# A change to a kernel

A Trainium2 kernel in Tile. Each change is traced through the code before it is run; then its result is given, and at the end why.

## The inputs

From the reference program:

~~~python
D_MODEL = 1024
BATCH = 1
SEQ = 1024
DEPTH = 2
GRID_W = 64
CTX_LEN = 256
EPS = 1e-6
D_FF = 4 * D_MODEL
D_FOURIER = D_MODEL // 2
FOURIER_GROUPS = 4
FOURIER_CH = D_FOURIER // FOURIER_GROUPS
D_SSM = D_MODEL - D_FOURIER
SSM_GROUP = 16
SSM_GROUPS = D_SSM // SSM_GROUP
SSM_STATE = 64
DT_MIN = 0.001
DT_MAX = 0.1
DA_HEAD_DIM = 64
DA_V_DIM = 2 * DA_HEAD_DIM
DA_HEADS = D_MODEL // DA_V_DIM
ROPE_THETA = 10000.0
Q_BLOCK = 128
N_EVEN = (DEPTH + 1) // 2
N_ODD = DEPTH // 2
kernel_name = "hybrid_fourier_s5_diffattn_prefix_dit"
F32 = jnp.float32
_first_inputs = setup_inputs
_narrow_inputs = setup_inputs
~~~

The reference program's inputs, by name, type and shape:

~~~text
x: float32 [1, 1024, 1024]
c: float32 [1, 1024]
ctx: float32 [1, 256, 1024]
c_ctx: float32 [1024]
norm1_g: float32 [2, 1024]
norm2_g: float32 [2, 1024]
ada_w: float32 [2, 1024, 6144]
ada_b: float32 [2, 6144]
mlp_w1: float32 [2, 1024, 4096]
mlp_w2: float32 [2, 4096, 1024]
ev_w_in: float32 [1, 1024, 1024]
ev_w_out: float32 [1, 1024, 1024]
ssm_a_re: float32 [1, 2, 32, 64]
ssm_a_im: float32 [1, 2, 32, 64]
ssm_log_dt: float32 [1, 2, 32]
ssm_b_re: float32 [1, 2, 32, 64, 16]
ssm_b_im: float32 [1, 2, 32, 64, 16]
ssm_c_re: float32 [1, 2, 32, 16, 64]
ssm_c_im: float32 [1, 2, 32, 16, 64]
ssm_d: float32 [1, 512]
ssm_w_glu: float32 [1, 512, 512]
ssm_b_glu: float32 [1, 512]
od_w_in: float32 [1, 1024, 3072]
od_w_out: float32 [1, 1024, 1024]
od_q_norm: float32 [1, 64]
od_k_norm: float32 [1, 64]
od_lambda: float32 [1, 4, 64]
od_head_norm: float32 [1, 128]
~~~

## The kernel

This version passes the check below. Parts that the changes do not touch are left out, as marked.

~~~python
import math
import numpy as np
import concourse.bass as bass
import concourse.tile as tile
from concourse import mybir
from concourse.masks import make_identity
F32 = mybir.dt.float32
F32R = mybir.dt.float32r
I32 = mybir.dt.int32
AF = mybir.ActivationFunctionType
ALU = mybir.AluOpType
AX = mybir.AxisListType
D = 1024
SEQ = 1024
CTX = 256
NTOK = SEQ + CTX
DFF = 4096
EPS = 1e-6
NH = 8
NC = 161
# ... lines 21 to 27 left out
    for _ in range(3):
# ... lines 29 to 34 left out
LAT = [(0, 512), (512, 512)]
ALL = [(0, 512), (512, 512), (1024, 256)]
MIX = [(0, 512), (1024, 256), (512, 512)]
# ... lines 38 to 40 left out
    def v(self, *shape, p=(0, 128), o=0):
        n = int(np.prod(shape))
        a = self.t[p[0]:p[1], o:o + n]
        if len(shape) > 1:
            names = "abcdefg"[:len(shape)]
            a = a.rearrange("p (%s) -> p %s" % (" ".join(names), " ".join(names)),
                            **{c: s for c, s in zip(names[1:], shape[1:])})
        return a
    def raw(self, off, dims, p=(0, 128)):
# ... lines 50 to 52 left out
    def free(self):
        self.pool.release()
class Ring:
    def __init__(self, pool, name, bufs, n, dt):
        self.pool, self.name, self.n, self.dt, self.bufs, self.i = pool, name, n, dt, bufs, 0
    def next(self, dt=None):
        self.i += 1
        return Buf(self.pool.tile([128, self.n], dt or self.dt, name=f"{self.name}_{self.i}", tag="t"), self.n)
    def v(self, *shape, **kw):
        return self.next().v(*shape, **kw)
    def free(self):
        self.pool.release()
# ... lines 65 to 67 left out
    def v(self, *shape):
        return self.places.pop(0)
# ... lines 70 to 72 left out
    def v(self, *shape):
        r = self.rings[self.i // self.k % len(self.rings)]
        self.i += 1
        return r.v(*shape)
def Turn(buf, n, o=0):
# ... lines 78 to 80 left out
        return buf.v(1024, o=o + 1024 * i[0])
# ... lines 82 to 93 left out
        self.k, self.src, self.raw, self.tiles, self.held = k, [], {}, {}, {}
        self.nl = self.ns = self.ng = self.nd = 0
        self.limit, self.pieces, self.eng = None, 1, ("a", "p")
        self.extra, self.depth, self.turn = [], 2, 0
    def add(self, ap, ring="W"):
        self.src.append((ap, ring))
    def load(self):
        if self.nl < min(len(self.src), self.limit or len(self.src)):
            self.turn = (self.turn + 1) % (3 + len(self.extra))
            v = self.k.R.v(1024) if self.turn < 3 else self.extra[self.turn - 3]
            self.k.nc.sync.dma_start(out=v, in_=self.src[self.nl][0])
            self.raw[self.nl] = v
            self.nl += 1
    def ahead(self, elo=None):
        while self.nl < min(self.ns + self.depth, self.limit or len(self.src)):
            self.load()
        while self.ns in self.raw and self.room():
            self.split(elo)
    def room(self):
        ring = self.src[self.ns][1]
        return ring in self.k.wring and self.held.get(ring, 0) < self.k.wring[ring][1]
    def split(self, elo=None):
        for _ in self.parts(self.pieces, elo):
            pass
    def parts(self, n, elo=None):
# ... lines 119 to 125 left out
        self.held[name] = self.held.get(name, 0) + 1
        raw, m = self.raw.pop(i), 1024 // n
        self.tiles[i] = t
# ... lines 129 to 133 left out
    def get(self, *shape):
        i = self.ng
        while self.ns <= i:
            self.split()
        self.ng += 1
        return self.tiles.pop(i).v(2, *shape)
    def done(self, n=1, elo=None):
        for _ in range(n):
            self.held[self.src[self.nd][1]] -= 1
            self.nd += 1
        self.ahead(elo)
class Kern:
    def __init__(self, tc, I, out, dbg=None):
        self.tc, self.nc, self.I, self.out, self.dbg = tc, tc.nc, I, out, dbg or {}
        self.uid = 0
        self.bg, self.small, self.put_off = [], [], False
    def _pool(self, name, bufs, side):
        self.uid += 1
        return self.tc.alloc_tile_pool(name=f"{name}{self.uid}", bufs=bufs,
                                       side={"L": "left", "R": "right"}[side], reuse_waits="tile")
    def buf(self, name, n, r=False, side="L"):
        pool = self._pool(name, 1, side)
        return Buf(pool.tile([128, n], F32R if r else F32, name=f"{name}_{self.uid}", tag="t"), n, pool)
    def ring(self, name, bufs, n, r=False, side="L"):
        pool = self._pool(name, bufs, side)
        return Ring(pool, f"{name}{self.uid}", bufs, n, F32R if r else F32)
# ... lines 160 to 162 left out
    def psum_pool(self):
# ... lines 164 to 166 left out
        self.pp = self.tc.alloc_tile_pool(name=f"psum{self.uid}", bufs=1, space=bass.MemoryType.PSUM,
# ... lines 168 to 170 left out
        self.PS = [self.pp.tile([128, 512], F32, name=f"bank{self.uid}_{i}") for i in range(8)]
# ... lines 172 to 177 left out
        self.PS = [s[:, 512 * i:512 * i + 512] for i in range(3) for s in self.SC] + [self.TB, self.PV]
        self.pos = {}
    def bank(self, *banks):
        i = self.pos.get(banks, 0)
        self.pos[banks] = i + 1
        return self.PS[banks[i % len(banks)]]
    def pb(self):
        return self.bank(*self.spare)
    def later(self, key, gen):
        self.bg.append((key, gen))
    def step(self, n=1):
        for _ in range(n):
            while self.bg:
                try:
                    next(self.bg[0][1])
                    break
                except StopIteration:
                    self.bg.pop(0)
# ... lines 196 to 198 left out
    def flush_norm(self, t0):
        self.finish(("norm", t0))
    def flush(self):
        while self.bg:
            self.step()
    def go(self, gen, n=None):
        while n is None or n > 0:
            try:
                next(gen)
            except StopIteration:
                break
            n = None if n is None else n - 1
# ... lines 211 to 223 left out
        for _ in range(min(n, len(self.small))):
# ... lines 225 to 228 left out
    def tt(self, o, a, b, op):
        self.vec_op(self.nc.vector.tensor_tensor, out=o, in0=a, in1=b, op=op)
    def vcopy(self, o, a):
        self.vec_op(self.nc.vector.tensor_copy, out=o, in_=a)
    def ptt(self, o, a, b, op):
        self.nc.gpsimd.tensor_tensor(out=o, in0=a, in1=b, op=op)
    def stt(self, o, a, s, b, op0, op1):
        self.vec_op(self.nc.vector.scalar_tensor_tensor, out=o, in0=a, scalar=s, in1=b, op0=op0, op1=op1)
    def split(self, src, hi, lo, ehi="a", elo="v"):
        nc = self.nc
        if ehi == "a":
            nc.scalar.copy(hi, src)
        else:
            nc.vector.tensor_copy(hi, src)
        e = nc.vector if elo == "v" else nc.gpsimd
        e.tensor_tensor(out=lo, in0=src, in1=hi.bitcast(F32), op=ALU.subtract)
    def mm3(self, ps, lh, ll, rh, rl, first, last):
        mm = self.nc.tensor.matmul
        mm(ps, lhsT=lh, rhs=rh, start=first, stop=False)
        mm(ps, lhsT=lh, rhs=rl, start=False, stop=False)
        mm(ps, lhsT=ll, rhs=rh, start=False, stop=last)
# ... lines 250 to 255 left out
        for t0, n in LAT:
            yield
            self.nc.sync.dma_start(out=self.xb[t0], in_=self.I["xt"][:, :, t0:t0 + n])
    def xv(self, t0, n):
        b = min(t0 // 512, 2) * 512
        return self.xb[b][:, :, t0 - b:t0 - b + n]
    def rstd_steps(self, ms, y, u):
        steps = [lambda: self.nc.vector.tensor_scalar(out=y.bitcast(I32), in0=ms.bitcast(I32), scalar1=-0.5,
                                                      scalar2=1597463007.0, op0=ALU.mult, op1=ALU.add)]
        for _ in range(3):
# ... lines 266 to 270 left out
        for add in self.square(acc, x, d, n):
            add()
    def square(self, acc, x, d, n):
        m, q = len(acc), acc[d] if d < len(acc) else self.E.v(n)
        self.nc.scalar.activation(out=q, in_=x, func=AF.Square)
        e = self.ptt if (d % m if d < 6 else d < 7) and m > 1 else self.tt
        return [lambda: e(acc[d % m], acc[d % m], q, ALU.add)] if d >= m else []
    def norm_scale(self, acc, n, wait, gap):
        nc, m = self.nc, n // 128
        for _ in range(wait):
            yield
        ps = self.pb()
# ... lines 283 to 295 left out
        for _ in range(gap):
# ... lines 297 to 325 left out
    def norm(self, layer, which, t0, n, acc, wait=1, gap=2, pause=None):
        yield from self.norm_scale(acc, n, wait, gap)
        y, last = self.rs, None
# ... lines 329 to 342 left out
        nc, I = self.nc, self.I
        self.pp = None
        self.psum_std()
        self.spare, self.ready, self.alt = (5, 6), {}, True
        self.keep = []
# ... lines 348 to 366 left out
        self.W, self.R = self.ring("W", 3, 2048, True), self.ring("R", 3, 1024)
        self.E, self.S = self.ring("E", 5, 512), self.ring("S", 6, 32)
        self.wring = {"W": [self.W, 3]}
        self.ws = Stream(self)
# ... lines 371 to 385 left out
    def mod_col(self, layer, j, cond):
        return self.modc[:, layer, cond, j, :]
    def fin_mod(self, layer, j, conds=(0, 1)):
# ... lines 389 to 395 left out
    def ada_dve(self, layer):
        nc, I = self.nc, self.I
        late = None
        def sums(acc, conds):
            ps = self.PS[7]
            for j in range(2):
                for c in conds:
                    nc.tensor.matmul(ps[:, 2 * j + c:2 * j + c + 1], lhsT=acc[:, c, 128 * j:128 * j + 128],
                                     rhs=self.ones[:, 0:1], start=True, stop=True)
        def place(chunk, conds):
            d0 = 2 * chunk % 8
            for c in conds:
                self.tt(self.modc[:, layer, c, chunk // 4, d0:d0 + 2], self.PS[7][:, c:c + 3:2],
                        self.adab[:, layer, 2 * chunk:2 * chunk + 2], ALU.add)
            if chunk % 4 == 3:
                self.fin_mod(layer, chunk // 4, conds)
        for chunk in range(25):
            conds = (0, 1) if chunk < 8 else (0,)
            if chunk < 24:
                acc = self.Y.v(2, 256)
            for kh in range(2):
                if chunk < 24:
                    w = self.R.v(4, 256)
                    nc.sync.dma_start(out=w, in_=I["ada_w"][layer, 512 * kh:512 * kh + 512,
                                                            256 * chunk:256 * chunk + 256]
                                      .rearrange("(k p) c -> p k c", p=128))
                yield
                if late and kh:
                    place(late[0], late[2])
                    late = None
                for k in range(4) if chunk < 24 else ():
                    for c in conds:
                        s = self.cs[:, 4 * kh + k, c:c + 1]
                        if kh + k == 0:
                            self.ts(acc[:, c], w[:, k], s, ALU.mult)
                        else:
                            self.stt(acc[:, c], w[:, k], s, acc[:, c], ALU.mult, ALU.add)
                    if k == 1:
                        yield
                yield
                if late:
                    sums(late[1], late[2])
                yield
            late = (chunk, acc, conds)
    def exp_small(self, o, x, tmp):
        ts, tt, stt = self.ts, self.tt, self.stt
# ... lines 442 to 457 left out
        ts, tt, stt = self.ts, self.tt, self.stt
# ... lines 459 to 461 left out
        first, n = self.cut(n), len(self.small)
# ... lines 463 to 503 left out
    def ada_pe(self, layer, j, slot, ahead, w=None, then=None, per=2):
# ... lines 505 to 536 left out
        nc, tt = self.nc, self.tt
# ... lines 538 to 547 left out
        m, t0, q = sm[3:6]
# ... lines 549 to 579 left out
        bb, tt = self.bbb.v(2, 32, 16), self.tt
# ... lines 581 to 589 left out
    def ssm_w(self, c, T, pool=2):
# ... lines 591 to 624 left out
        ps, mm = self.bank(4), nc.tensor.matmul
# ... lines 626 to 641 left out
    def ssm_v(self, c, d):
        col, tt = d * 16 + 4 * c, self.tt
# ... lines 644 to 649 left out
        V, T = self.Vr.v(2, 4, 16, 8), self.E.v(4, 16, 8)
# ... lines 651 to 664 left out
    def proj_cm(self, w, t0, n, every=8):
        ps = self.bank(0, 1, 2, 3)[:, :n]
        hh, hl = self.hv(t0, n)
# ... lines 668 to 673 left out
        ps = self.bank(0, 1, 2, 3)[:, :n]
        hh, hl = self.hv(t0, n)
# ... lines 676 to 682 left out
        ps, (hh, hl) = [self.bank(0, 1, 2, 3)[:, :n] for _ in w], self.hv(t0, n)
# ... lines 684 to 714 left out
        at = lambda d, i: d * L + 32 * i
        runs = [(0, 33, 32), (33, 161, 161)]
        n = 0
        for lo, hi, end in runs:
# ... lines 719 to 742 left out
        P, M = zp.v(640), zp.v(640, o=640)
        for t0, n in ALL:
# ... lines 745 to 762 left out
        nc, I = self.nc, self.I
# ... lines 764 to 769 left out
        for src, n in tables:
# ... lines 771 to 786 left out
        ps, quad = self.bank(4, 5, 6), (0, 64, 32, 96)
# ... lines 788 to 801 left out
        for job, (name, _, lts, n, t0, m0) in enumerate(jobs):
# ... lines 803 to 843 left out
    def f_mm(self, ps, w, e, t0, n, step=True):
# ... lines 845 to 853 left out
        put = []
# ... lines 855 to 871 left out
    def out_loads(self, u):
        nc, (c, h) = self.nc, divmod(u, 2)
        U, W, M = self.load_u(self.Ur, c, h), self.Wo.v(2, 512), self.Mo.v(4, 128)
# ... lines 875 to 877 left out
    def ssm_out(self, yS):
# ... lines 879 to 884 left out
        def gather(i):
            b = Ho.next()
            for gg, ri in ((0, 0), (0, 1), (1, 0), (1, 1)):
                src = self.xh.raw(16 * ri + i, [[L + 32, 2], [32, NC]], p=(64 * gg, 64 * gg + 64))
# ... lines 889 to 891 left out
        H = [gather(0), gather(1)]
# ... lines 893 to 916 left out
        self.hbufs = [self.buf("hl", 8192, True) for _ in range(2)]
        h0, h1 = self.hbufs
        yS.update({0: h0.v(2, 4, 512), 512: h0.v(2, 4, 512, o=4096), SEQ: h1.v(2, 4, CTX, o=4096)})
        self.yr = self.ring("yt", 2, 8 * NC)
        for c in range(4):
# ... lines 922 to 924 left out
            for t0, n in ALL[2:] + LAT:
                j0 = 33 + t0 // 8 if t0 < SEQ else 0
                src = y[:, :, j0:j0 + n // 8].rearrange("p t c -> p c t")
# ... lines 928 to 932 left out
        for t0, n in ALL[2:] + LAT:
# ... lines 934 to 948 left out
    def out_s(self, yG, hook):
        nc, W, late = self.nc, {}, []
        for t0, n in MIX:
# ... lines 952 to 974 left out
    def l0_stream(self):
        I, add = self.I, self.ws.add
# ... lines 977 to 985 left out
    def first(self):
        nc, I, b = self.nc, self.I, self.buf
# ... lines 988 to 992 left out
        self.hbufs = [self.ring("hl", 1, n, True, "R") for n in (8192, 8192, 4096)]
        h0, h1, hc = (r.next(dt) for r, dt in zip(self.hbufs, (F32R, F32, F32)))
        self.hx = {0: self.halves(h0, 512)}
        self.pwb, self.bbb = b("pw", 576, side="R"), b("bb", 1024, side="R")
        V = [self.ring("V", 1, 1024, side="R")]
# ... lines 998 to 1000 left out
        self.Y, self.Ypair = Fixed([hc.v(512, o=512 * i) for i in range(4)] + [vt.v(256, o=288), vt.v(256, o=544)]), 1
        self.ws.eng = ("a", "v")
# ... lines 1003 to 1006 left out
        turn, w0, self.alt, self.put_off = Turn(h1, 8), [], False, True
        self.ssm_params(par, sw.v(14, 32, o=96), sw.v(2, 4, 32, o=544))
        self.put_off = False
        ada = [self.ada_pe(0, 1, turn, 8, then=(0, w0)), self.ada_pe(0, 0, turn, 8, w=w0)]
        next(ada[0])
        self.drip(28)
        norm = self.norm_full(0, 0, 0, 512)
# ... lines 1014 to 1016 left out
        for _ in range(3):
# ... lines 1018 to 1020 left out
        for t0 in (512, SEQ):
# ... lines 1022 to 1028 left out
        self.ws.limit = 3
        W = [self.ws.get(8, 128) for _ in range(2)]
# ... lines 1031 to 1033 left out
        def slots():
# ... lines 1035 to 1039 left out
        slot = slots()
# ... lines 1041 to 1048 left out
        def beside(cur, todo):
            def f(k):
                self.go(cur, 1)
                for g, n in todo(k):
                    self.go(g, n)
            return f
# ... lines 1055 to 1078 left out
        self.ws.limit = 4
# ... lines 1080 to 1088 left out
        for _ in W:
            self.ws.done()
        self.alt = True
        W = self.ws.get(8, 128)
# ... lines 1093 to 1095 left out
        U = {0: [self.load_u(self.Vr, 0, j) for j in range(2)]}
# ... lines 1097 to 1113 left out
        self.ws.eng = ("a", "p")
# ... lines 1115 to 1130 left out
        self.ws.limit = self.f_end
        for r in [Ur] + V[::-1] + [self.bbb, self.pwb]:
            r.free()
        T = [b("T", 768) for _ in range(2)]
# ... lines 1135 to 1138 left out
        for cts, js, m in (((0, 1), (3, 4), 4), ((2, 3), (5,), 2)):
            A = self.ring("A", m, 1024, side="R")
# ... lines 1141 to 1158 left out
        for r in self.zp[::-1] + [self.cmb] + T[::-1]:
            r.free()
        self.go(f, 1)
        self.Zcb.free()
        yS = {}
        self.later("ssm", self.ssm_out(yS))
        self.go(f, 5)
        self.step()
        self.go(f, 5)
        self.Zb.free()
        self.ws.limit, W = self.stop, []
        put = self.out_f_ctx(W)
        while next(f, 0) is None:
            self.step(3)
            self.go(self.lx, len(put) == 2)
            for _ in range(2):
                if put:
                    self.f_add(*put.pop(0))
        self.dump("yF", self.yF[:, 0].bitcast(F32).rearrange("p a b -> p (a b)"))
        self.ws.ahead()
        self.out_f(W)
        self.flush()
        yFb.free()
        self.yr.free()
# ... lines 1183 to 1189 stand in the diff
        self.glu(yS, yG)
        self.dump("yG", h1.v(4096).bitcast(F32))
        self.spare = (6, 7)
        self.hx = {t: self.halves(h, n) for h, (t, n) in zip(self.hbufs, ALL)}
        self.out_s(yG, self.norm_hook(0, 1, (0, 512, SEQ), wait=(6, 5)))
        self.alt = True
        self.dump("x1", self.xL.v(8192))
        G.free()
    def halves(self, buf, n):
        return [buf.v(2, 8, n)[:, i] for i in range(2)]
    def hx_views(self, b0, b1, bc=None):
        self.hx = {0: b0, 512: b1}
        if bc is not None:
            self.hx[1024] = bc
# ... lines 1204 to 1274 stand in the diff
        nc.sync.dma_start(out=l, in_=I["lam"].rearrange("p (a b) -> p a b", a=4))
        self.tt(l[:, 0], l[:, 0], l[:, 1], ALU.mult)
        self.tt(l[:, 2], l[:, 2], l[:, 3], ALU.mult)
        nc.vector.tensor_reduce(out=t[:, 0], in_=l[:, 0:4:2], axis=AX.X, op=ALU.add)
        self.exp_small(t[:, 1], t[:, 0], (t[:, 2], t[:, 3], t[:, 4]))
        self.tt(t[:, 0, 0:1], t[:, 1, 1:2], t[:, 1, 0:1], ALU.subtract)
        self.ts(self.nlam, t[:, 0, 0:1], -LAM_INIT, ALU.add)
    def tables(self, stage):
        nc, I = self.nc, self.I
        tab, g, rp = self.tabb.v(4, 8, 64), self.tabb.v(4, 64, o=2048), stage.bitcast(F32)
        nc.sync.dma_start(out=self.tabb.v(256, o=2048), in_=I["qk_g"])
        nc.sync.dma_start(out=rp, in_=I["rope"])
# ... lines 1287 to 1291 left out
    def proj_stream(self):
        for n, pi in enumerate(PANELS):
            for kp in range(4):
                ring = ("W", "H", "W", "W") if n == 0 else ("W", "W", "W", "X")
                self.ws.add(self.I["od_in"][pi, kp].rearrange("p a b -> p (a b)"), ring[kp])
# ... lines 1297 to 1338 left out
    def attn_proj(self, begin, rings, last):
        nc = self.nc
        first, split, store = [], [], []
        for n, pi in enumerate(PANELS):
            kind, half = pi // 2, pi % 2
            begin(n)
            nt = 8 if kind == 0 or n == 5 else 10
            W = [None] * 4
            for t in range(nt):
                if n == 0 and t % 4 == 0:
                    self.flush_norm(128 * t)
                tr, fs, ready = iter(()), iter(()), None
                if store:
                    tr = store.pop(0)
                if split:
                    ready = split.pop(0)
                if first:
                    k1, h1, t1, p1 = first.pop(0)
# ... lines 1357 to 1361 left out
                hh, hl = self.hv(128 * t, 128)
                for k in range(8):
# ... lines 1364 to 1371 left out
                    if k == 2 and ready:
                        k1, h1, t1, ob = ready
                        h, T = rings[0].v(8, 2, 64), rings[1].v(8, 128)
# ... lines 1375 to 1388 left out
        def rest(banks):
            for t, ps in zip((8, 9), banks):
                hh, hl = self.hv(128 * t, 128)
# ... lines 1392 to 1411 left out
    def core_q(self, h, half):
        src = self.qd[2 * h:2 * h + 2, :, :, 512 * half:512 * half + 512].rearrange("m e p c -> p m e c")
# ... lines 1414 to 1422 left out
    def attn_core(self, P, rest, more, tail):
# ... lines 1424 to 1449 left out
        def combine(it):
            st, P = it["st"], it["P"]
# ... lines 1452 to 1456 left out
        def combine_tail(it):
            P = it["P"]
            self.stt(P[0][:, POOL:], P[1][:, POOL:], it["st"][:, 1, 4:5], P[0][:, POOL:], ALU.mult, ALU.add)
        def turn(it, c0):
# ... lines 1461 to 1484 left out
        def norm(h, halves):
# ... lines 1486 to 1510 left out
        n, outs, ready = len(seq), [], []
        at = lambda i: seq[i] if 0 <= i < n else None
        for i in range(n + 5):
            cur, last, turned, old, done = (at(i - j) for j in range(5))
# ... lines 1515 to 1547 left out
            if i == 1:
                oS, wr = more()
# ... lines 1550 to 1572 left out
    def out_attn(self, oS, hook):
        for t0, n in LAT:
            for ds in ((0, 1, 2), (3, 4, 5), (6, 7)):
                w, ps = {}, {}
                def mm(d, ks):
                    for k in ks:
                        self.mm3(ps[d], w[d][:, 0, k], w[d][:, 1, k], oS[:, 0, k, t0:t0 + n],
                                 oS[:, 1, k, t0:t0 + n], k == 0, k == 7)
                        if k % 4 == 3:
                            self.step()
                def end(d):
                    x = self.xv(t0, n)[:, d]
                    self.stt(x, ps[d], self.mod_col(1, 2, 0)[:, d:d + 1], x, ALU.mult, ALU.add)
                    hook(t0, n, d)
                    self.step()
                early = t0 + ds[0] == 0
                for d in ds:
                    w[d], ps[d] = self.ws.get(8, 128), self.bank(*((0, 2, 4) if early else (1, 0, 3, 2, 5, 4)))
# ... lines 1591 to 1593 left out
                    else:
                        end(d)
                        self.ws.done()
                if early:
                    for d in ds:
                        mm(d, (7,))
                    self.ws.done()
                    for d in ds:
                        end(d)
                    self.ws.done(2)
# ... lines 1604 to 1621 stand in the diff
        acc = [self.Y.v(n) for _ in range(self.Ypair)]
        for d in range(8):
            self.sumsq(acc, self.xv(t0, n)[:, d], d, n)
            self.drip(3)
            if d % every == every - 1:
                yield
        yield from self.norm(layer, which, t0, n, acc, wait, gap, pause)
# ... lines 1629 to 1634 stand in the diff
            for d in range(8):
                self.ws.add(self.I["od_out"][d].rearrange("p a b -> p (a b)"), "K" if t == 0 and d == 3 else "W")
        self.mlp_stream(1)
    def hx_free(self):
        for b in self.hbufs[::-1]:
            b.free()
    def run(self, upto=99):
        with self.tc.manual_schedule():
            self.setup()
            self.weights()
            self.first()
            self.second()
        for r in (self.S, self.E, self.R, self.W, self.xL):
            r.free()
        for b in self.keep[::-1]:
            b.free()
# ... lines 1651 to 1664 stand in the diff
        self.qd = dt([16, 2, 128, SEQ], F32R, name="q_d")
        self.kd = dt([16, 128, NTOK], F32R, name="kk_d")
        self.vd = dt([8, 128, 10, 128], F32, name="v_d")
        xd = dt([128, 3, SEQ], F32, name="x_d")
        xs = self.xL.v(8, SEQ)[:, 5:8]
        self.tabb = b("tab", 2304, side="R")
        rings = [self.ring("hs", 2, 1024, True, "R")]
        self.heads = {}
        self.later("tab", self.tables(rings[0].v(1024)))
        def begin(n):
            if n == 1:
                self.flush()
                nc.sync.dma_start(out=xd, in_=xs)
                H2.free()
                self.Y.free()
                self.wx = b("wx", 2048, True)
                self.wring["X"] = [self.wx, 1]
                self.ws.extra, self.ws.depth = [self.xC.v(1024), self.xC.v(1024, o=1024)], 5
                rings.append(self.ring("T", 2, 1024, side="R"))
# ... lines 1684 to 1686 left out
        def last(t):
            if t == 4:
                e = self.S.v(1)
                nc.scalar.activation(out=e, in_=self.onec, func=AF.Exp)
                rings[1].free()
                rings[0].free()
                self.tabb.free()
                self.xC.free()
                self.Kr = self.ring("K", 2, 2560, True, "R")
                self.core_load(0)
                self.core_q(0, 0)
        rest = self.attn_proj(begin, rings, last)
        self.psum_core()
        P = [self.ring(n, k, m, side="R") for n, k, m in (("P", 2, 1280), ("R", 1, 1280), ("s2", 3, 32))]
        rings = [Alt([P[0], P[0]]), Alt([P[1]]), P[2]]
        hook = self.norm_hook(1, 1, (0, 512), wait=(2, 3))
        big, parts, self.early = [], [], []
# ... lines 1704 to 1711 stand in the diff
            oS = big[0].v(2, 8, 1024)
            big.append(self.out_attn(oS, hook))
            return oS, big[3]
        def tail(i):
            if i == -7:
                self.ws.limit, self.ws.eng = self.ws.ns + 2, ("a", "v")
                self.ws.load()
                self.ws.load()
                parts.extend(self.ws.parts(4) for _ in range(2))
            if -7 < i < 0:
                self.go(parts[i > -4], 1 + (i % 2))
            if i == 0:
                self.ws.limit, self.wring["K"] = None, [self.Kr.next(), 1]
                self.ws.ahead()
            if i == 3:
                nc.sync.dma_start(out=xs, in_=xd)
            if i in (-1, 0, 1) or i > 3 and len(self.early) < 5:
                self.early.append(next(big[4]))
        self.attn_core(rings, rest((self.TB, self.PV)), more, tail)
        oSb, *pr, gen = big
        oS = oSb.v(2, 8, 1024)
# ... lines 1733 to 1751 stand in the diff
    cm = np.zeros((128, 128), np.float64)
    for k in range(65):
        cm[:, k] = np.cos(2 * np.pi * (i * k % 128) / 128)
    for k in range(1, 64):
        cm[:, 64 + k] = np.sin(2 * np.pi * (i * k % 128) / 128)
    def dft(n):
# ... lines 1758 to 1762 left out
    a = dft(SEQ).reshape(2, 4, 128, 513)
    big = np.stack([a[..., 0:257], a[..., 256:513]]).transpose(0, 2, 3, 1, 4)
    small = dft(CTX).transpose(1, 0, 2)
    half = 32
    inv = np.float32(10000.0) ** (-np.arange(0, half, 2, dtype=np.float32) / np.float32(half))
    tok = np.arange(SEQ)
    C, S = np.zeros((SEQ, 64)), np.zeros((SEQ, 64))
    for ax, pos in enumerate((tok // 64, tok % 64)):
        a = (pos.astype(np.float32)[:, None] * inv).astype(np.float64)
        o = 32 * ax
        C[:, o:o + 16] = C[:, o + 16:o + 32] = np.cos(a)
        S[:, o:o + 16], S[:, o + 16:o + 32] = -np.sin(a), np.sin(a)
    rope = np.stack([C, S]).reshape(2, 8, 128, 64).transpose(2, 0, 1, 3)
    f = lambda a: np.ascontiguousarray(a, dtype=np.float32)
    return dict(dft_c=f(cm), dft_l=f(big), dft_s=f(small), rope=f(rope.reshape(128, 1024)))
def _layout(x, c, ctx, c_ctx, norm1_g, norm2_g, ada_w, ada_b, mlp_w1, mlp_w2, ev_w_in, ev_w_out,
            ssm_a_re, ssm_a_im, ssm_log_dt, ssm_b_re, ssm_b_im, ssm_c_re, ssm_c_im, ssm_d, ssm_w_glu,
            ssm_b_glu, od_w_in, od_w_out, od_q_norm, od_k_norm, od_lambda, od_head_norm):
    A = np.asarray
    x, ctx = A(x)[0], A(ctx)[0]
# ... lines 1783 to 1828 left out
def kernel(**inputs):
# ... lines 1830 to 1833 left out
    arrays, I = {}, {}
    for name, a in _layout(**inputs).items():
        arrays[f"in_{name}_dram"] = a
        I[name] = nc.dram_tensor(f"in_{name}_dram", a.shape, F32, kind="ExternalInput").ap()
# ... lines 1838 to 1843 left out
~~~

## The check

Each version is built for the chip and then run in the instruction-level simulator with its race detector on. The run must end, and the outputs must be finite and agree with the reference within bounds. A version can fail by a data race, a semaphore race, a deadlock, NaN or inf, wrong values, a read of memory that it has not written, or a refusal by the build. The simulator fills memory that was never written with NaN and refuses most reads of bytes that still belong to an earlier tile. Tile gives a tile its slot at its first write; tiles of one tag take their slots in the order in which the code first writes them, while other ready work may be reordered; a deadlock over slots is found when the kernel is built. The race detector takes semaphore waits and drains, with what follows from them, as order. Queue order serves between TensorE's matmuls and transposes, except in the row-tile case below; on another engine it does not order a compute instruction's write after an earlier compute instruction's read, whatever the distance. It also counts as data races, when nothing orders them, two engines on one PSUM bank and 32-partition quadrant, reads included; two matmuls from different row tiles of one tiling mode into one bank and quadrant; and two Pool instructions in which different Q7 cores both read or both write the same 16 partitions, the cores being counted from each operand's start partition. A wait on an engine's compute instruction covers its earlier compute instructions. Most reads of SBUF or PSUM bytes last written under another tensor's name are refused, padding included.

## Change 1, to the kernel above

~~~diff
--- before.py
+++ after.py
@@ -1183,7 +1183,7 @@
         h0, h1 = self.hbufs
         hc = b("hc", 4096, True)
         self.hbufs.append(hc)
-        self.Y, self.Ypair = self.ring("Y", 3, 512), 1
+        self.Y, self.Ypair = self.ring("Y", 2, 512), 1
         G = self.ring("G", 3, 2048, True, "R")
         self.wring["G"] = [G, 3]
         yG = {0: h1.v(2, 4, 512), 512: h1.v(2, 4, 512, o=4096), SEQ: hc.v(2, 4, CTX)}
@@ -1204,71 +1204,279 @@
     def hv(self, t0, n):
         b = min(t0 // 512, 2) * 512
         return [a[:, :, t0 - b:t0 - b + n] for a in self.hx[b]]
+    WINO = ("B11", "B21", "T2", "T3", "T1", "B22", "T4")
+    LAST = (0, 1, 4, 5, 2, 3, 6, 7)
     def mlp_stream(self, layer):
-        I, add = self.I, self.ws.add
-        up = lambda f: add(I["w1"][layer, f].rearrange("p a b -> p (a b)"))
-        down = lambda f: add(I["w2"][layer, f].rearrange("p a b -> p (a b)"))
-        for f in range(3):
-            up(f)
-        for i in range(0, DFF // 128, 2):
-            down(i)
-            down(i + 1)
-            for f in (i + 3, i + 4):
-                if f < DFF // 128:
-                    up(f)
-    def mlp(self, layer, blocks, order, H, hook, before=None):
-        nf, nt = DFF // 128, sum(n for _, n in blocks)
-        hb = [b.v(2, nt) for b in H]
-        def up(f, w, bl, steps=()):
-            o = hb[f % 3]
-            for t0, n in bl:
-                ps = self.bank(0, 1)[:, :n]
-                hh, hl = self.hv(t0, n)
-                for k in range(8):
-                    self.mm3(ps, w[:, 0, k], w[:, 1, k], hh[:, k], hl[:, k], k == 0, k == 7)
-                    if k in steps and self.bg and self.bg[0][0][0] == "norm":
-                        self.step()
-                e = self.E.v(n)
-                self.nc.scalar.activation(out=e, in_=ps, func=AF.Relu)
-                self.nc.scalar.activation(out=e, in_=e, func=AF.Square)
-                self.split(e, o[:, 0, t0:t0 + n], o[:, 1, t0:t0 + n], elo="p")
+        for f in range(32):
+            self.ws.add(self.I["w1"][layer, f].rearrange("p a b -> p (a b)"))
+    def down_weights(self, layer, plain, passes):
+        nc, I, raw = self.nc, self.I, {}
+        end = 14 + 2 * passes
+        def load(u, i):
+            if u < end:
+                raw[u, i] = r = self.R.v(1024)
+            if u < 14:
+                c, q = divmod(u, 2)
+                o = r.rearrange("p (h f c) -> p h f c", h=2, f=2)
+                for j in range(2):
+                    src = I["w2"][layer, 4 * c + 2 * j + i].rearrange("p (h q d) e -> p h q (d e)", h=2, q=2)
+                    nc.sync.dma_start(out=o[:, :, j], in_=src[:, :, q])
+            elif u < end:
+                o, d = r.rearrange("p (h f c) -> p h f c", h=2, f=4), self.LAST[4 * (u % 2) + 2 * i]
+                for j in range(4):
+                    nc.sync.dma_start(out=o[:, :, j], in_=I["w2"][layer, 28 + j][:, d:d + 2])
+        load(0, 0)
+        load(0, 1)
+        yield
+        n, tile = 0, None
+        for u in range(end):
+            load(u + 1, 0)
+            A11, A21, A12, A22 = (raw[u, i][:, 512 * j:512 * j + 512] for i in range(2) for j in range(2))
+            if u < 14:
+                S1, S2, S3 = (self.E.v(512) for _ in range(3))
+                src = [A11, A12, S2, S3, S1, S2] + [A21] * plain + [A22]
+            else:
+                src = [A11, A21, A12, A22]
+            for i, a in enumerate(src):
+                if u < 14:
+                    if i == 2:
+                        self.tt(S1, A21, A22, ALU.add)
+                        self.tt(S2, S1, A11, ALU.subtract)
+                    if i == 3:
+                        self.tt(S3, A11, A21, ALU.subtract)
+                    if i == 5:
+                        self.tt(S2, A12, S2, ALU.subtract)
+                if n % 2 == 0:
+                    tile = self.W.next()
+                w = tile.v(2, 4, 128, o=1024 * (n % 2))
+                self.split(a, w[:, 0].rearrange("p a b -> p (a b)"), w[:, 1].rearrange("p a b -> p (a b)"), elo="p")
+                n += 1
+                if i == len(src) - 2 and u < 14 or u > 13 and i == 1:
+                    load(u + 1, 1)
+                yield w
+    def mlp(self, layer, order, slots, sc, ready, hook, before):
+        nc, blocks = self.nc, sorted(order)
+        ctx = len(order) == 3
+        mb = self.buf("M", 8192)
+        place = mb.v(16, 512)
+        hd = self.tc.dram_tile([16, 8, 128, 1024], F32R, name=f"h_w{layer}")
+        fl = lambda a: a.bitcast(F32)
+        P = [place[:, 0:4], place[:, 4:8]]
+        turn = ([10, 12, 14] if ctx else [8, 10, 12, 14]) * 50
+        total = (14 * 8 + 16) if ctx else (14 * 7 + 8)
+        gen, Wq, count = self.down_weights(layer, ctx, 1 + ctx), [], [0, -1]
+        def make(k=1):
+            for _ in range(k):
+                if count[0] < total and 2 * (count[0] // 2 - 3) + 1 <= count[1]:
+                    Wq.append(next(gen))
+                    count[0] += 1
+        def used():
+            count[1] += 1
+            make(2)
+        def results(u, C):
+            def keep(i, src, elo="p"):
+                t = turn.pop(0) if u < 15 else (12, 14)[i % 2]
+                o = place[:, t:t + 2]
+                self.split(src, o[:, 0].bitcast(F32R), o[:, 1].bitcast(F32R), elo=elo)
+                nc.sync.dma_start(out=fl(hd)[u, i], in_=o.rearrange("p a b -> p (a b)"))
+            if ctx:
+                keep(7, place[:, 8 + u % 2])
+                yield
+            keep(0, C["11"])
+            yield
+            if u > 13:
+                for i, q in ((1, "21"), (2, "12"), (5, "22")):
+                    keep(i, C[q])
+                    yield
+                return
+            T = self.E.v(512)
+            self.tt(T, C["12"], C["11"], ALU.subtract)
+            keep(4, T, "v")
+            yield
+            keep(5, C["22"])
+            yield
+            self.tt(T, C["22"], T, ALU.subtract)
+            keep(2, T)
+            yield
+            self.tt(C["12"], C["22"], C["12"], ALU.subtract)
+            keep(3, C["12"])
+            yield
+            keep(1, C["21"])
+            yield
+            self.tt(C["21"], C["21"], T, ALU.subtract)
+            keep(6, C["21"], "v")
+            yield
+        C, done, left = [{} for _ in range(16)], [], [len(order)] * 32
+        def up(f, w, t0, n, beside):
+            ps, (hh, hl), u = self.bank(0, 1)[:, :n], self.hv(t0, n), f // 2
+            for k in range(8):
+                self.mm3(ps, w[:, 0, k], w[:, 1, k], hh[:, k], hl[:, k], k == 0, k == 7)
+                beside(k)
+            if t0 < SEQ:
+                e = P[u % 2][:, 2 * (f % 2) + t0 // 512]
+                C[u][f"{1 + f % 2}{1 + t0 // 512}"] = e
+            else:
+                e = place[:, 8 + u % 2, 256 * (f % 2):256 * (f % 2) + 256]
+            nc.scalar.activation(out=e, in_=ps, func=AF.Relu)
+            nc.scalar.activation(out=e, in_=e, func=AF.Square)
+            left[f] -= 1
+            if left[2 * u] + left[2 * u + 1] == 0:
+                done.append(results(u, C[u]))
+            self.step(2)
+        def norms(k):
+            if k in (0, 3, 5, 6, 7) and self.bg and self.bg[0][0][0] == "norm":
                 self.step()
-        def down(f, w, last):
-            for t0, n in blocks:
-                for d in range(8):
-                    ps = self.bank(2, 3, 4, 5)[:, :n]
-                    for i in range(2):
-                        a = hb[(f + i) % 3]
-                        self.mm3(ps, w[i][:, 0, d], w[i][:, 1, d], a[:, 0, t0:t0 + n], a[:, 1, t0:t0 + n],
-                                 i == 0, i == 1)
-                    if last and (t0, n) == blocks[-1] and d == 7:
-                        self.ws.pieces = 2
-                        self.ws.done(1, elo="p")
-                        self.ws.done(1, elo="v")
-                        self.ws.pieces = 1
-                    x = self.xv(t0, n)[:, d]
-                    g = self.mod_col(layer, 5, 0 if t0 < SEQ else 1)[:, d:d + 1]
-                    self.stt(x, ps, g, x, ALU.mult, ALU.add)
-                    if last:
-                        hook(t0, n, d)
-                    if last or d % 2:
-                        self.step()
+            keeps(k)
+        def keeps(k):
+            if k % 3 == 0 and done:
+                if next(done[0], 0) == 0:
+                    done.pop(0)
+        tiles, tasks = {}, [(c, j, p) for c in range(7) for j in range(7) for p in range(2)]
+        tasks += [(7, j, p) for js in ((0, 1), (2, 5)) for p in range(2) for j in js]
+        def get(o, v):
+            tiles[o] = v
+            nc.gpsimd.dma_start(out=v, in_=hd[2 * o[0] + o[2], o[1]].rearrange("p (a b) -> p a b", a=2))
+        n_slots, fetched = len(slots), [0]
+        def fetch(n):
+            for _ in range(n):
+                i = fetched[0]
+                if i < len(tasks):
+                    get(tasks[i], slots[i % n_slots][1])
+                    fetched[0] += 1
+        def fetch_free(*free):
+            while fetched[0] < n_slots and slots[fetched[0]][0] in free:
+                fetch(1)
+        def fetch_ctx(c):
+            if ctx and c < 8:
+                for p in range(2):
+                    get((c, 7, p), sc[2 * (c % 2) + p])
         w = [self.ws.get(8, 128) for _ in range(3)]
         for t0, n in order:
-            if before:
-                before(t0, n)
+            before(t0, n)
             for f in range(3):
-                up(f, w[f], [(t0, n)], (0, 3, 5, 6, 7))
+                up(f, w[f], t0, n, norms)
                 if (t0, n) == order[-1]:
                     self.ws.done()
-        for i in range(0, nf, 2):
-            down(i, [self.ws.get(8, 128) for _ in range(2)], i + 2 >= nf)
-            if i + 2 < nf:
-                self.ws.done(2)
-            for f in (i + 3, i + 4):
-                if f < nf:
-                    up(f, self.ws.get(8, 128), blocks)
-                    self.ws.done()
+        for f in range(3, 30):
+            w = self.ws.get(8, 128)
+            for t0, n in blocks:
+                up(f, w, t0, n, keeps)
+            self.ws.done()
+        self.flush()
+        next(gen)
+        fetch_free(None)
+        w = [self.ws.get(8, 128) for _ in range(2)]
+        free = [None]
+        for t0, n in blocks:
+            for f in (30, 31):
+                make(f - 29 if count[0] < 2 else 0)
+                up(f, w[f - 30], t0, n, keeps)
+            free.append(t0)
+            if t0 != blocks[-1][0]:
+                fetch_free(*free)
+        self.ws.done(2)
+        make(6)
+        fetch_ctx(0)
+        fetch_free(*free)
+        bank = lambda: self.bank(0, 1, 2, 3, 4, 5)
+        M = [{(0, 0): 0, (0, 1): 1, (2, 0): 2, (2, 1): 3, (3, 0): 8, (3, 1): 9, (4, 0): 10, (4, 1): 11},
+             {(0, 0): 4, (0, 1): 5, (2, 0): 6, (2, 1): 7, (3, 0): 12, (3, 1): 13, (4, 0): 14, (4, 1): 15}]
+        x = lambda d, t0: self.xv(t0, CTX if t0 == SEQ else 512)[:, d]
+        gate = [self.mod_col(layer, 5, c) for c in range(2)]
+        def to_x(src, d, t0):
+            self.stt(x(d, t0), src, gate[t0 // SEQ][:, d:d + 1], x(d, t0), ALU.mult, ALU.add)
+        def together(dp):
+            q, e = divmod(dp, 2)
+            m = {j: place[:, M[q][j, e]] for j in (0, 2, 3, 4)}
+            to_x(m[0], dp, 0)
+            self.ptt(m[2], m[0], m[2], ALU.add)
+            yield
+            self.ptt(m[3], m[2], m[3], ALU.add)
+            yield
+            to_x(m[3], dp + 4, 0)
+            self.ptt(m[2], m[2], m[4], ALU.add)
+            yield
+            to_x(m[2], dp, 512)
+            self.ptt(m[4], m[3], m[4], ALU.add)
+            yield
+            to_x(m[4], dp + 4, 512)
+            yield
+        tog = [together(dp) for dp in range(4)]
+        for c in range(7):
+            for q in range(2):
+                cps = {}
+                def context(w, e, part, dh):
+                    ps = cps[e] = self.PS[6 + e][:, :CTX]
+                    for p in range(2):
+                        b = tiles[c, 7, p].rearrange("p a (f c) -> p a f c", f=2)
+                        self.mm3(ps, w[:, 0, p, e], w[:, 1, p, e], b[:, 0, part], b[:, 1, part],
+                                 p + part == 0, p + part == 2)
+                    if part:
+                        to_x(ps, 2 * q + e + 4 * dh, SEQ)
+                for j in range(7):
+                    if ctx and j == 6:
+                        w = Wq.pop(0).rearrange("p h (f d) e -> p h f d e", f=2)
+                        for e in range(2):
+                            context(w, e, 0, 1)
+                        used()
+                    w = Wq.pop(0).rearrange("p h (f d) e -> p h f d e", f=2)
+                    for e in range(2):
+                        ps, dl, dh = bank(), 2 * q + e, 4 + 2 * q + e
+                        for p in range(2):
+                            b = tiles[c, j, p]
+                            self.mm3(ps, w[:, 0, p, e], w[:, 1, p, e], b[:, 0], b[:, 1], p == 0, p == 1)
+                        if j in (1, 5, 6):
+                            to_x(ps, dh if j == 6 else dl, 512 if j == 5 else 0)
+                        else:
+                            m = place[:, M[q][j, e]]
+                            if c:
+                                self.tt(m, ps, m, ALU.add)
+                            else:
+                                self.vcopy(m, ps)
+                    if ctx and j in (0, 1, 6):
+                        for e in range(2):
+                            context(w, e, int(j > 0), int(j == 6))
+                    used()
+                    if q:
+                        fetch(2)
+                    elif j == 0:
+                        fetch_ctx(c + 1)
+                    if c + q == 0:
+                        keeps(0)
+                    if c == 6 and q:
+                        self.go(tog[j > 3], 2 if j % 4 < 2 else 1)
+        def last(w, d, t0, n):
+            ps = bank()[:, :n]
+            for f in range(4):
+                if t0 < SEQ:
+                    b = tiles[7, (0, 2, 1, 5)[2 * (f % 2) + t0 // 512], f // 2]
+                else:
+                    b = tiles[7, 7, f // 2].rearrange("p a (f c) -> p a f c", f=2)[:, :, f % 2]
+                self.mm3(ps, w[:, 0, f], w[:, 1, f], b[:, 0], b[:, 1], f == 0, f == 3)
+            to_x(ps, d, t0)
+        for i, d in enumerate(self.LAST):
+            if i == 0:
+                self.go(tog[0])
+            if i == 1:
+                self.go(tog[1])
+            self.go(tog[2 + (i > 1)], 3)
+            w = Wq.pop(0)
+            for t0, n in (blocks[0], blocks[2 if ctx else 1]):
+                last(w, d, t0, n)
+                hook(t0, n, d, i)
+            used()
+        for g in tog:
+            self.go(g)
+        mb.free()
+        if ctx:
+            ready(0)
+            for i, d in enumerate(self.LAST):
+                last(Wq.pop(0), d, 512, 512)
+                used()
+                hook(512, 512, d, i)
+                self.step(3)
+                if i % 2:
+                    ready(i)
     def lam_setup(self):
         nc, I = self.nc, self.I
         l, t = self.E.v(4, 64), self.S.v(5, 2)
@@ -1604,18 +1812,19 @@
                 yield
     def norm_hook(self, layer, which, at_once=(0,), pool=False, wait=(2, 2)):
         acc, left = {}, {}
-        def hook(t0, n, d):
+        def hook(t0, n, d, i=None):
+            i = d if i is None else i
             if t0 in at_once:
-                if d == 0:
+                if i == 0:
                     acc[t0] = [self.Y.v(n) for _ in range(2 if pool else 1)]
                 for add in left.pop(t0, []):
                     add()
-                left[t0] = self.square(acc[t0], self.xv(t0, n)[:, d], d, n)
-                if d == 7:
+                left[t0] = self.square(acc[t0], self.xv(t0, n)[:, d], i, n)
+                if i == 7:
                     for add in left.pop(t0):
                         add()
                     self.later(("norm", t0), self.norm(layer, which, t0, n, acc[t0], *wait))
-            elif d == 7:
+            elif i == 7:
                 self.later(("norm", t0), self.norm_full(layer, which, t0, n, 3))
         return hook
     def norm_full(self, layer, which, t0, n, wait=1, gap=2, every=2, pause=None):
@@ -1629,6 +1838,7 @@
     def weights(self):
         self.l0_stream()
         self.mlp_stream(0)
+        self.up_end = len(self.ws.src)
         self.proj_stream()
         self.stop = len(self.ws.src)
         for t in range(2):
@@ -1651,14 +1861,32 @@
         self.pp.release()
     def second(self):
         nc, b = self.nc, self.buf
-        H2, H0, H1 = (b(f"H{i}", 2 * NTOK, True) for i in (2, 0, 1))
-        self.wring["H"] = [H2, 1]
         self.later("ada", self.ada_dve(1))
         self.later("lam", iter((self.lam_setup(),)))
         hook = self.norm_hook(1, 0, pool=True, wait=(3, 3))
-        self.mlp(0, ALL, MIX, [H0, H1, H2], hook, before=lambda t0, n: self.flush_norm(t0))
-        H1.free()
-        H0.free()
+        self.ws.limit, H2 = self.up_end, []
+        def ready(k):
+            if k == 0:
+                H2.append(b("H2", 2048, True))
+                self.wring["H"] = [H2[0], 1]
+            elif k == 3:
+                self.ws.limit = self.stop
+                self.ws.load()
+                self.ws.load()
+                self.ws.split("p")
+                self.ws.split("v")
+            elif k == 5:
+                self.ws.split("p")
+            elif k == 7:
+                self.ws.pieces = 2
+                self.ws.split("v")
+                self.ws.pieces = 1
+        h0, h1, hc = (h.v(2, 8, n) for h, (_, n) in zip(self.hbufs, ALL))
+        slots = [(0, h0[:, :, i]) for i in range(6)] + [(512, h1[:, :, i]) for i in range(4)] + \
+                [(0, h0[:, :, i]) for i in (6, 7)] + [(512, h1[:, :, i]) for i in range(4, 8)]
+        sc = [hc[:, :, 2 * i:2 * i + 2].rearrange("p a b c -> p a (b c)") for i in range(4)]
+        self.mlp(0, MIX, slots, sc, ready, hook, lambda t0, n: self.flush_norm(t0))
+        H2 = H2[0]
         self.dump("x2", self.xL.v(8192))
         self.dump("x2c", self.xC.v(2048))
         dt = self.tc.dram_tile
@@ -1704,8 +1932,8 @@
         def more():
             self.wx.free()
             self.hx_free()
+            self.Y, self.Ypair = self.ring("Y", 2, 512), 1
             big.append(b("oS", 2 * 8 * 1024, True))
-            self.Y, self.Ypair = self.ring("Y", 2, 512), 1
             big.extend(self.ring(n, k, 1280) for n, k in (("P", 1), ("R", 1), ("wT", 2)))
             for r, a in zip(rings, big[1:3]):
                 r.rings.append(a)
@@ -1733,19 +1961,24 @@
         for r in P[::-1] + pr[::-1]:
             r.free()
         self.Kr.free()
-        hb0 = b("hb0", 2 * 8 * 512, True)
-        v0, v1 = hb0.v(2, 8, 512), oS[:, :, :, 0:512]
-        self.hx_views([v0[:, 0], v0[:, 1]], [v1[:, 0], v1[:, 1]])
+        hb0 = b("hb0", 2 * 8 * 512, True, "R")
+        v0 = hb0.v(2, 8, 512)
+        self.hx_views([v0[:, 0], v0[:, 1]], None)
         for _ in gen:
             pass
+        oSb.free()
+        hb1, hb2 = b("hb1", 2 * 8 * 512, True), b("hb2", 6 * 1024, True)
+        v1 = hb1.v(2, 8, 512)
+        self.hx_views([v0[:, 0], v0[:, 1]], [v1[:, 0], v1[:, 1]])
         self.ws.eng = ("a", "p")
         self.psum_std()
-        H = [b(f"H{i}", 2 * SEQ, True) for i in range(3)]
         self.dump("x3", self.xL.v(8192))
-        def put(t0, n, d):
+        def put(t0, n, d, i):
             nc.sync.dma_start(out=self.out[:, d, t0:t0 + n], in_=self.xL.v(8, SEQ)[:, d, t0:t0 + n])
-        self.mlp(1, LAT, LAT, H, put, before=lambda t0, n: self.flush_norm(t0))
-        for h in H[::-1] + [hb0, self.Y, oSb]:
+        slots = [(None, hb2.v(6, 2, 512)[:, i]) for i in range(6)] + [(0, v0[:, :, i]) for i in range(8)] + \
+                [(512, v1[:, :, i]) for i in range(8)]
+        self.mlp(1, LAT, slots, (), None, put, lambda t0, n: self.flush_norm(t0))
+        for h in (hb2, hb1, self.Y, hb0):
             h.free()
 def _constants():
     i = np.arange(128)
~~~

### Trace

1. The diff, hunk by hunk.
- `first`: ring `Y` goes from 3 slots to 2 of [128,512].
- `mlp_stream`: only the 32 w1 panels go through `ws`. `down_weights` (new) loads w2 through ring `R`, forms sums in `E`, and splits into ring `W`.
- `mlp`: a Winograd 2x2 down product. It adds buffer `M` (8192 fp32), DRAM tile `h_w`, PSUM banks 0-5, and banks 6/7 for context.
- `norm_hook`: takes a position `i`.
- `weights`: adds `up_end`. `second`: new limits, `H2` made late, `slots` and `sc` over the old `hl` and `hc` buffers.
- `more`: `Y` moves below `oS`. The layer-1 tail gets `hb0` on the right, then `hb1` and `hb2`.

2. Winograd algebra. S1=A21+A22, S2=S1-A11, S3=A11-A21, S4=A12-S2 (written into S2).
- `src` is [A11, A12, S2, S3, S1, S4, (A21), A22], with products j = 0..6.
- T1=C12-C11 is kept at 4. C22 is kept at 5. T2=C22-T1 is kept at 2. T3=C22-C12 is kept at 3. B21=C21 is kept at 1, and T4=C21-T2 at 6.
- The pairs are A11·B11, A12·B21, S2·T2, S3·T3, S1·T1, S4·B22, A22·T4.
- The standard form is U2=P1+S2T2, U3=U2+S3T3, C11=P1+P2, C12=U2+S1T1+S4B22, C21=U3-A22·T4' with T4'=T2-B21, C22=U3+S1T1.
- Here T4=B21-T2, so A22·T4 is added.

3. Does `together` match? x(dp,0) gets m0 plus j=1. m2 becomes U2 and m3 becomes U3, which goes to x(dp+4,0), with j=6 also going there. m2+m4 goes to x(dp,512), with j=5 also going there. m4+U3 goes to x(dp+4,512). All four match.

4. Order inside `together`: m[3] = m2+m3 reads m2 before `m[2] = m2+m4` overwrites it. The next m4 is m3+m4, with m3 = U3 intact. Pool writes the areas of `M` and Vector reads them, and Tile tracks the tensor `M`.
- Is the last j ready? In c=6, q=1, `tog[0]` advances at j=0..3 by 2,2,1,1, `tog[1]` at j=4..6 by 2,2,1, and `tog[2]`, `tog[3]` are not involved: `tog[j > 3]` is index 0 for j≤3 and 1 for j=4..6.
- Both have dp//2=0, so they use q=0 entries. These ended in the q=0 loop of c=6. This closes.
- `tog[2]` and `tog[3]` start in the LAST loop, after q=1. This closes too.

5. Is M's space shared safely? `place` is 16 areas of 512. P uses 0-7, context uses 8-9, and `turn` uses 10,12,14 (layer 0) or 8..15.
- The u≥15 results use 12/14. M entries 0-7 are written at c=0: q=0 takes 0,1,2,3,8,9,10,11 and q=1 takes 4-7 and 12-15.
- At c=0 the last `results` generators may still hold P[1] (u=15, areas 4-7), P[0] (u=14, areas 0-3) and context 8/9. A generator keeps u=14 values in areas 0-3 until run.
- Is u=14 drained before j=0 of c=0 writes `place[0]`? After f=29 (u=14) the generator needs ctx 1 + 4 = 5 yields plus the stop. Each `up` with `keeps` drains at k=0,3,6: three per call. f=30,31 over three blocks gives 18 calls, so u=14 is done.
- u=15 is appended at the last `up`, so nothing of it drains there. In c=0 `keeps(0)` runs once per j of q=0, after that j's copies. Its order is keep(7) (area 9) after j=0, keep(0) area 4 after j=1, then keep 1, 2, 5 after j=2,3,4.
- Area 9 is written at j=3 of q=0, after keep(7) ran at j=0. Areas 4-7 are written at q=1. Area 8 at j=3 belongs to u=14, long kept.
- The staging areas 12/14 take i%2: 7→14, 0→12, 1→14, 2→12, 5→14, and q=1 writes 12 at j=3. Done in time.
- j=4 of q=0 writes 10,11, which are staging areas of u=14 only. This closes.

6. Does P get reused safely in the main loop? `up` for u=k+2 overwrites P[k%2]; `results(k)` needs 8 steps in layer 0. Between them, u=k+1 gives 6 calls × 3 = 18 steps, enough.
- In the head loop, f=0,1,2 run per block, with `norms` calling `keeps`. u=0 is complete in the last block at f=1. f=2 writes P[1] and f=3 follows, while f=4 writes P[0]. That leaves 3+9 steps before f=4, against 8 needed.
- Layer 1 has 7 steps with two blocks: f=2 gives 3 and f=3 gives 6, so 9 ≥ 8 calls. `next(done[0],0)` returns None at a yield and pops at the end. This closes.

7. h_w reads against writes. Readers are `get` on gpsimd and writers `sync`. Task (c,j,p) reads hd[2c+p, j]. Early fetches touch c=0, units 0 and 1, long stored. Slots 20, 22: how far does the prefetch run?
- 18 slots: 6+4+2+4 = 16, minus the first sum: h0 0-5, h1 0-3, h0 6-7, h1 4-7 gives 16. Tasks per c are 14, so 16 slots cover c=0 and two more.
- fetch(2) occurs only when q=1, after `used()`. At c=0,q=1,j it fetches tasks 16+2j, whose slot (16+2j)%16 = 2j holds task 2j, that is (0,j,·). That tile's last reader is q=1, j itself, already issued. This closes.
- At c=6,q=1 the fetches reach task 16+84..16+97. Tasks total 98+8=106, and c=7 tasks are 98..105, all fetched by index 106. Slot reuse trails by 16, so this holds.

8. `tiles[c,7,p]` in layer 0: sc[2(c%2)+p], fetched for c+1 at c,q=0,j=0, over sc last read at c-1. c=7's tile is fetched at c=6 into parity 1. The keep(7) of units 14 and 15 must precede it, and both do.
- Context b is [2 halves, f=2, 256]. keep(7) stores place[8+u%2] as two 256 halves. Shapes agree.

9. Context parts. Context needs A11 and A12 at dh=0, A21 and A22 at dh=1. At j=0, `w`=A11 starts (part 0). At j=1, A12 is part 1 and stops. At j=6, A21 is popped first as part 0, then A22 as part 1. `src` holds [A21]+A22 at positions 6 and 7. This agrees.
- The groups in banks 6 and 7 stay open over j=0's and j=1's main matmuls, which use banks 0-5. Does a norm use bank 6 or 7 then? `self.flush()` precedes, and `step` is not called inside the c loop. `start` is `p + part == 0`, true only at p=0, part 0; stop at p+part==2. This closes.

10. Weight tile supply. Each W tile holds two w. `make` condition: 2*(count//2-3)+1 <= used. Tile n/2 reuses the tile of three earlier, whose second view is index 2*(n/2-3)+1.
- count=0: -5 ≤ -1 holds. count=6: 1 ≤ -1 fails. So six are made first, and 7 after used() reaches index 1. This is consistent.
- But `next(gen)` runs first: its first `yield` returns None, and loads (0,0),(0,1) are issued. During f=30, `make(f-29 if count<2)` makes 1 at f=30, then 2 at f=31, in the first block, so count becomes 3. W tiles have 3 slots, with two held by `w[30]`, `w[31]`.
- Count 1 and 2 share one tile: the third slot. Count 3 (n=2) calls `self.W.next()`, which needs the slot of the tile of f=29 or 30. Sequence per block: f=30: `make(1)` when count=0, count becomes 1; f=31: count=1<2, make(2), giving 3.

11. Does the third w deadlock? The third split writes a tile in the slot of panel f=30, whose readers include f=30 matmuls of later blocks, emitted afterwards.
- Slot order: panels f=29, 30, 31 occupy three slots. tile0 (n=0) takes f=29's. n=2's tile takes f=30's slot.
- The Tile release of f=30 depends on all accessors, including blocks 2 and 3 of f=30, which come later in code. The split is on Scalar (`nc.scalar.copy(hi, src)`) and would then wait for matmuls whose PSUM banks 0,1 need Scalar's Relu evacuations, emitted after the blocked copy. Under `manual_schedule` the code order is kept.

12. Step 10 counted `make(f - 29 if count[0] < 2 else 0)` as the argument f-29: f=30 gives 1, f=31 gives 2. `make` tests `count[0] < total and 2 * (count[0] // 2 - 3) + 1 <= count[1]` per turn, with no bound by the held panels, so the second turn at f=31 does run with count 2: -3 ≤ -1 holds. Its `next(gen)` resumes with n=2, i=2 (u=0<14), and `n % 2 == 0` calls `W.next()`, whose `split` writes it at once.
- Could a fourth slot exist? `self.ring("W", 3, 2048, True)` gives three, and `self.wring = {"W": [self.W, 3]}` confirms it. f=30 and f=31 come from `ws.get` before the loop and are read at every block.
- Does `used()` or `done(2)` come earlier? `self.ws.done(2)` follows the loop, and only counts. Were f=30 or f=31 on another ring? `mlp_stream` adds with the default "W".
- So the write of n=2 waits on f=30's last matmul (block SEQ in layer 0), while that matmul follows Relu work on Scalar queued behind the copy.

13. Remaining places, briefly. `ready` at k=3 calls `self.ws.load()` twice after the down loads end. Layer 1 `hb1`, `hb2` follow `oSb.free()`; the sum of space cannot be formed from printed lines. `Y` with 2 slots: `norm_hook(1,0,pool=True)` takes two per block, and at_once is block 0 only, so two serve.

14. Forecast: the riskiest place is the third down weight made within the first block of f=30/31, which needs a W slot still held by a panel with later readers. The algebra, DRAM hand-over and slot rotation close. The expected failure is a slot deadlock, found at the build; the doubt lies in the left-out lines of `parts` and the scheduler.

Verdict before the run: it deadlocks (chance of passing: 30 in 100).

### Result

The version deadlocked.

~~~text
DeadlockException: Deadlock detected!
Tile Y51_4_4410 (needed by I-4411, InstActivation from kernel.py::275) is waiting for a slot of tag 't' of pool 'Y51' (bufs=2); all of that tag's slots are held by Y51_2_4241, Y51_3_4347.
If the tiles on a line above must be live at the same time, raise bufs= for their tag or give some of them another tag.
  line 2072, in kernel: with _tile.TileContext(nc) as tc:
~~~

## Trying a fix

The message names Y51_4_4410, first written by I-4411, the Square in `square` (line 275), in a two-slot ring held by Y51_2_4241 and Y51_3_4347. An ada accumulator is first written by `ts`, so the place is likely `out_s`. Its hook opens one accumulator for each of 0, SEQ and 512 (`MIX`), and the queued norms, `wait=(6, 5)`, still need SEQ's and the row `y` that block 0's norm itself draws from `Y`. Change 1 set this off with `self.ring("Y", 2, 512)` in `first`. This repair takes three slots there but two beside `M`: 1024 + 8192 equals the former 1536 + 7680. So the queued norms must end before `Y` is made again in `second`. Step 11 names a like slip: the third down weight takes panel 30's `W` slot; `make(1)` per panel stops at two views of one tile.

~~~diff
--- before.py
+++ after.py
@@ -1184,5 +1184,5 @@
         hc = b("hc", 4096, True)
         self.hbufs.append(hc)
-        self.Y, self.Ypair = self.ring("Y", 2, 512), 1
+        self.Y, self.Ypair = self.ring("Y", 3, 512), 1
         G = self.ring("G", 3, 2048, True, "R")
         self.wring["G"] = [G, 3]
@@ -1370,5 +1370,5 @@
         for t0, n in blocks:
             for f in (30, 31):
-                make(f - 29 if count[0] < 2 else 0)
+                make(1 if count[0] < 2 else 0)
                 up(f, w[f - 30], t0, n, keeps)
             free.append(t0)
@@ -1862,4 +1862,7 @@
     def second(self):
         nc, b = self.nc, self.buf
+        self.flush()
+        self.Y.free()
+        self.Y = self.ring("Y", 2, 512)
         self.later("ada", self.ada_dve(1))
         self.later("lam", iter((self.lam_setup(),)))
~~~

`first` has its three slots again, and `flush` emits every norm reader before the ring is freed and made with two slots, so the space beside `M` stays as change 1 planned it. Two slots serve ada's two live chunks and the paired block-0 accumulator. Ada now steps earlier and shares `R` with the panel loads, a small risk. Larger is the unseen rest: the whole new product, its DRAM hand-over, and the layer-1 buffers have not passed the scheduler or the simulator. Chance of passing: 60 in 100.

The patched version passed the check.

The run passes, so three slots in `first` and two from `second` on build and agree with the reference; the patched version was not run on a chip. It cures the slot fault. "the queued norms must end" is too strong: what matters here is their last reads of its tiles, the accumulators and the rows `y` drawn from it, which `flush` emits before the old ring is freed. That three slots would not fit beside `M` is unproven. Given up: queued norms interleaved with the `mlp` head. No run tested the `make` hunk alone.

## Why change 1 failed

The stated slot rule decides the case: a tile gets its slot at its first write, and a slot comes back only after its holder's last access. `norm_hook(0, 1, (0, 512, SEQ), wait=(6, 5))` counts all three blocks as `at_once`, and the last reads of their accumulators sit in queued norms. Before the change the third slot of `Y` let SEQ's accumulator, the row `y` of block 0's norm and the accumulator of 512 be live at once. The norm's own draw from the ring, `self.Y.v(n)`, is in left-out lines, and so are the calls of the hook in `out_s`. The printed loop over `MIX` and the printed hook give one accumulator for each of three blocks: Y51_1 for block 0, Y51_2 for SEQ and the waiting Y51_4 for 512, while Y51_3 is the row `y` of block 0's norm.

On a chip. The build stops while the instructions are being ordered, so no program exists and nothing reaches a chip.

The trace in hindsight. The forecast of a slot deadlock was right. It was reached by a wrong cause: steps 10 to 12 blame ring `W`, while the message names pool Y51.

Step 13 is false: "at_once is block 0 only, so two serve" looked only at `norm_hook(1, 0, pool=True)`. The hook in `first` lists three blocks with one `Y` each, and each block's norm draws one more, against two slots.

Step 5 is false as worded in "staging areas of u=14 only": `turn` serves every u below 15. Its conclusion stands, since u=15 stages only through 12 and 14.

Step 7 miscounts with "18 slots" and "Slots 20, 22": `slots` has 16 entries in layer 0 and 22 in layer 1, and its later arithmetic rightly uses 16. Its "Early fetches touch c=0, units 0 and 1" is false too: tasks 14 and 15 in layer 0, and 14 to 21 in layer 1, belong to c=1, units 2 and 3. Those units are also stored long before, so its conclusion stands. Step 9 is false in that the context groups stay open over j=0's main matmuls: `context` is called after them, so the dh=0 groups are open over j=1's main matmuls only, and the dh=1 groups over j=6's. Its conclusion stands.

The `W` count itself (1, then 3 during the first block) agrees with the code, so a second deadlock is likely there. No run shows it: the build stopped at `Y` first, and the patched version already stops that count at 2. Doubts about the left-out `parts` were not settled.

To carry over. When a ring's slot count is cut, list every caller that still draws from it, queued background work included, and count the tiles whose last read sits in that queued work, as with SEQ's accumulator and the row `y` of block 0's norm in `first` here.
